# Adaptive-norm transformer block with S5 scan, attention and gated feed-forward

A Trainium2 kernel in Tile, and a series of changes to it. Each change is traced through the code, then its result is given.

The kernel streams weight tiles through `raw` on the SP queue, splits all but those of `wada` and `wg2` into `whi` and `wlo`, and multiplies these on TensorE into two `acc` PSUM tiles. Modulation columns come from `ada_block` generators. They are interleaved with `u_units`, which builds the SSM input, and with `tab_gen`, which builds the SSM tables. During the `qkv`, `z` and `wout` matmuls, `step()` gives one turn to `ada` and to the generator at the front of each of four `lanes`: SSM batches and tables in lanes 0 and 1, attention work in lanes 2 and 3. Small PSUM tiles rotate through three `ms` slots and large SBUF tiles through seven `s8` slots. Tracked accesses order producers and consumers, slots of one tag are taken in code order, and only SP is put under `tc.manual_schedule`.

## The kernel

This version passes the check below.

~~~python
import math
from contextlib import ExitStack
import concourse.bass as bass
import concourse.tile as tile
from concourse import mybir
F32 = mybir.dt.float32
F32R = mybir.dt.float32r
I32 = mybir.dt.int32
AF = mybir.ActivationFunctionType
ALU = mybir.AluOpType
AX = mybir.AxisListType
PSUM = bass.MemoryType.PSUM
D = 2048
HID = 5632
NB_F = HID // 512
EPS = 1e-6
LA = 2
NHL = 3
HP = 400
NTAB = 6
COLS = {}
_w = 0
for _n, _k in (("c", 16), ("w1", 16), ("w2", 16), ("bsh1", 16), ("bsc1", 16), ("bsh2", 16), ("bsc2", 16),
               ("wq", 1), ("wk", 1), ("are", 32), ("aim", 32), ("ldt", 32), ("d", 32), ("id", 128)):
    COLS[_n] = (_w, _w + _k)
    _w += _k
NSM = _w
def body(tc, sm, tabs, bc, brow, x, wada, wg2, win, wglu, wout, wgate, wup, wdown, out):
    nc = tc.nc
    V, A, PE, G, SP = nc.vector, nc.scalar, nc.tensor, nc.gpsimd, nc.sync
    es = ExitStack()
    pool = lambda name, bufs=1, **k: es.enter_context(tc.tile_pool(name=name, bufs=bufs, **k))
    const = pool("const")
    ring = pool("ring")
    act = pool("act")
    xp = pool("xp")
    acc_p = pool("accp", space=PSUM)
    ms_p = pool("msp", space=PSUM)
    def acc(shape, name="acc"):
        return acc_p.tile(shape, F32, name=name, tag="acc", bufs=2)
    def ms(shape, name="ms"):
        return ms_p.tile(shape, F32, name=name, tag="ms", bufs=3)
    smt = const.tile([128, NSM], F32, name="smt")
    A.dma_start(smt, sm)
    col = lambda n: smt[:, COLS[n][0]:COLS[n][1]]
    ident = col("id")
    ones = const.tile([128, 128], F32, name="ones")
    V.memset(ones, 1.0)
    def rsqrt(pool_, v, n, tag):
        y = pool_.tile([128, n], F32, name="rsy" + tag)
        t = pool_.tile([128, n], F32, name="rst" + tag)
        V.tensor_scalar(out=y.bitcast(I32), in0=v.bitcast(I32), scalar1=1, scalar2=None, op0=ALU.arith_shift_right)
        V.tensor_scalar(out=y.bitcast(I32), in0=y.bitcast(I32), scalar1=-1, scalar2=0x5F3759DF, op0=ALU.mult, op1=ALU.add)
        for _ in range(4):
            V.tensor_tensor(out=t, in0=y, in1=y, op=ALU.mult)
            V.tensor_tensor(out=t, in0=t, in1=v, op=ALU.mult)
            V.tensor_scalar(out=t, in0=t, scalar1=-0.5, scalar2=1.5, op0=ALU.mult, op1=ALU.add)
            V.tensor_tensor(out=y, in0=y, in1=t, op=ALU.mult)
        return y
    es.enter_context(tc.manual_schedule(engines={mybir.EngineType.SP}))
    def load(src):
        raw = ring.tile([128, 2, 512], F32, name="raw", bufs=6)
        SP.dma_start(raw.rearrange("p k n -> p (k n)"), src)
        return raw
    order = [win[b, kg * 2 + hf] for kg in range(4) for hf in range(2) for b in range(2)]
    for b in range(2):
        order += [win[blk, hf] for blk in (2 + b, 4 + b, 6 + b) for hf in range(8)]
    order += [wglu[nb, hf] for nb in range(2) for hf in range(4)]
    order += [wout[nb, hf] for nb, hfs in ((0, range(4)), (1, range(4)), (0, range(4, 6)), (1, range(4, 6)),
                                           (0, range(6, 8)), (1, range(6, 8)), (2, range(8)), (3, range(8))) for hf in hfs]
    order += [w[nb, hf] for nb in range(NB_F) for w in (wgate, wup) for hf in range(8)]
    order += [wdown[nb, hf] for nb in range(4) for hf in range(22)]
    order.reverse()
    ready = []
    def ahead(n):
        while len(ready) < n and order:
            raw = load(order.pop())
            hi = ring.tile([128, 2, 512], F32R, name="whi", bufs=NHL)
            lo = ring.tile([128, 2, 512], F32R, name="wlo", bufs=NHL)
            with tc.high_priority(offset=HP):
                A.copy(hi, raw)
                V.tensor_tensor(out=lo, in0=raw, in1=hi.bitcast(F32), op=ALU.subtract)
            ready.append((hi, lo))
    def take():
        ahead(LA)
        return ready.pop(0)
    def split(dst, src):
        A.copy(dst[:, :, 0], src)
        V.tensor_tensor(out=dst[:, :, 1], in0=src, in1=dst[:, :, 0].bitcast(F32), op=ALU.subtract)
    def mm_tok(ps, lhs, hl, j, first, last):
        hi, lo = hl
        for t in range(2):
            for n, (a, w) in enumerate(((0, hi), (0, lo), (1, hi))):
                PE.matmul(ps[:, t], lhsT=lhs(a, t), rhs=w[:, j], start=first and n == 0, stop=last and n == 2)
    s1 = ExitStack()
    sp1 = lambda name, bufs=1, **k: s1.enter_context(tc.tile_pool(name=name, bufs=bufs, **k))
    p1 = sp1("p1")
    p2 = sp1("p2")
    P8 = lambda shape, name, dt=F32: p2.tile(shape, dt, name=name, tag="s8", bufs=7)
    P4 = lambda shape, name, dt=F32: p2.tile(shape, dt, name=name, tag="s4", bufs=4)
    T4 = lambda shape, name: p2.tile(shape, F32, name=name, tag="t4", bufs=2)
    T2 = lambda shape, name: p2.tile(shape, F32, name=name, tag="t2", bufs=2)
    def WK(name):
        w = p2.tile([128, 3, 512], F32, name=name, tag="wk", bufs=2)
        def part(i, *shape):
            n = math.prod(shape)
            names = "abcd"[:len(shape)]
            v = w[:, i, 0:n]
            return v.rearrange(f"p ({' '.join(names)}) -> p {' '.join(names)}", **dict(zip(names, shape)))
        return part
    sc_t = p1.tile([128, 16], F32, name="sct")
    cs = const.tile([128, 16], F32, name="cs")
    A.activation(sc_t, col("c"), AF.Tanh, scale=0.5)
    V.tensor_scalar(out=sc_t, in0=sc_t, scalar1=0.5, scalar2=0.5, op0=ALU.mult, op1=ALU.add)
    V.tensor_tensor(out=cs, in0=sc_t, in1=col("c"), op=ALU.mult)
    c32 = p1.tile([128, 16, 32], F32, name="c32")
    V.memset(c32, 0.0)
    V.tensor_copy(c32[:, :, 0], cs)
    gcol = {n: const.tile([128, 16], F32, name=n) for n in ("g1", "sh1", "g2", "sh2")}
    gate1 = {}
    def ada_block(blk):
        ps = ms_p.tile([128, 512], F32, name="ada", bufs=1)
        for h in range(8):
            wt = load(wada[blk, h])
            for j in range(2):
                kc = h * 2 + j
                q = kc % 4
                PE.matmul(ps[32 * q:32 * q + 32], lhsT=c32[:, kc], rhs=wt[:, j], start=kc < 4, stop=kc >= 12)
            if h < 7:
                yield
        with tc.high_priority(offset=HP):
            kind, b = divmod(blk, 4)
            ev = T2([128, 512], "adaev")
            A.copy(ev, ps)
            cols = slice(b * 4, b * 4 + 4)
            if kind == 2:
                if b == 0:
                    gate1["t"] = P8([128, D], "gate1")
                G.dma_start(ev[1:2], brow[0:1, b * 512:(b + 1) * 512])
                pb = ms([128, 512], "adab")
                PE.matmul(pb, lhsT=ones, rhs=ev, start=True, stop=True)
                A.copy(gate1["t"][:, b * 512:(b + 1) * 512], pb)
            else:
                pc = ms([128, 4], "adac")
                for j in range(4):
                    PE.matmul(pc[:, j:j + 1], lhsT=ev[:, j * 128:(j + 1) * 128], rhs=ones[:, 0:1], start=True, stop=True)
                if kind in (0, 3):
                    n, bn = ("sh1", "bsh1") if kind == 0 else ("sh2", "bsh2")
                    V.tensor_tensor(out=gcol[n][:, cols], in0=pc, in1=col(bn)[:, cols], op=ALU.add)
                else:
                    n, bn, wn = ("g1", "bsc1", "w1") if kind == 1 else ("g2", "bsc2", "w2")
                    V.tensor_tensor(out=gcol[n][:, cols], in0=pc, in1=col(bn)[:, cols], op=ALU.add)
                    V.scalar_tensor_tensor(out=gcol[n][:, cols], in0=gcol[n][:, cols], scalar=1.0, in1=col(wn)[:, cols],
                                           op0=ALU.add, op1=ALU.mult)
        yield
    def ada_stream(blks):
        for b in blks:
            yield from ada_block(b)
    ada = ada_stream([12, 13, 14, 15, 16, 17, 18, 19, 8, 9, 10, 11])
    xt = [xp.tile([128, D], F32, name=f"x{t}", tag="x", bufs=2) for t in range(2)]
    for t in range(2):
        A.dma_start(xt[t], x[t])
    xnT = []
    def x_norm():
        ss1 = p1.tile([128, 2], F32, name="ss1")
        for t in range(2):
            junk = P8([128, D], "junk")
            A.activation(junk, xt[t], AF.Square, accum_out=ss1[:, t:t + 1])
            yield
        V.tensor_scalar(out=ss1, in0=ss1, scalar1=1.0 / D, scalar2=EPS, op0=ALU.mult, op1=ALU.add)
        rs1 = rsqrt(p1, ss1, 2, "a")
        yield
        V.tensor_scalar(out=xt[0], in0=xt[0], scalar1=rs1[:, 0:1], scalar2=None, op0=ALU.mult)
        A.mul(xt[1], xt[1], rs1[:, 1:2])
        yield
        for h in range(2):
            xn = P8([128, 8, 256], f"xnT{h}")
            for q in range(4):
                ps = ms([128, 2, 256], "tp")
                for k in range(2):
                    kc = h * 8 + q * 2 + k
                    for t in range(2):
                        PE.transpose(ps[:, k, t * 128:(t + 1) * 128], xt[t][:, kc * 128:(kc + 1) * 128], ident)
                (A.copy if q % 2 else V.tensor_copy)(xn[:, 2 * q:2 * q + 2], ps)
                if q % 2:
                    yield
            xnT.append(xn)
    def SC(n, w=32):
        return p1.tile([128, w], F32, name="ss_" + n)
    def tt(o, a, b, op):
        V.tensor_tensor(out=o, in0=a, in1=b, op=op)
    def ts(o, a, s1_, s2_, o0, o1=None):
        if o1 is None:
            V.tensor_scalar(out=o, in0=a, scalar1=s1_, scalar2=None, op0=o0)
        else:
            V.tensor_scalar(out=o, in0=a, scalar1=s1_, scalar2=s2_, op0=o0, op1=o1)
    dt_ = SC("dt"); ard = SC("ard"); th = SC("th"); tmpa = SC("ta"); tmpb = SC("tb"); tmpc = SC("tc"); tmpd = SC("td")
    pw = p1.tile([128, 5, 3, 32], F32, name="pw")
    rho4 = SC("rho4")
    el = p1.tile([128, 6, 2, 32], F32, name="el")
    bct = P8([128, 4, 32, 16], "bct")
    def s5_consts():
        MAGIC = 12582912.0
        stt = lambda o, a_, sc, b_, o0, o1: V.scalar_tensor_tensor(out=o, in0=a_, scalar=sc, in1=b_, op0=o0, op1=o1)
        def horner(o, x, cs_):
            ts(o, x, cs_[-1], None, ALU.mult)
            for c_ in cs_[-2:0:-1]:
                stt(o, o, c_, x, ALU.add, ALU.mult)
            ts(o, o, cs_[0], None, ALU.add)
        fact = math.factorial
        ki = p1.tile([128, 32], I32, name="ki")
        def vexp(o, x, kf, r):
            ts(r, x, -87.3, 88.7, ALU.max, ALU.min)
            ts(kf, r, 1.0 / math.log(2.0), MAGIC, ALU.mult, ALU.add)
            ts(kf, kf, MAGIC, None, ALU.subtract)
            for cst in (0.693359375, math.log(2.0) - 0.693359375):
                stt(r, kf, -cst, r, ALU.mult, ALU.add)
            ts(ki, kf, 127.0, 8388608.0, ALU.add, ALU.mult)
            horner(o, r, [1.0 / fact(n) for n in range(9)])
            tt(o, o, ki.bitcast(F32), ALU.mult)
            stt(o, x, -87.3, o, ALU.is_ge, ALU.mult)
        yield
        vexp(dt_, col("ldt"), tmpa, tmpb)
        tt(ard, col("are"), dt_, ALU.mult)
        tt(th, col("aim"), dt_, ALU.mult)
        yield
        vexp(tmpa, ard, tmpb, tmpc)
        tt(rho4, tmpa, tmpa, ALU.mult)
        tt(rho4, rho4, rho4, ALU.mult)
        yield
        C1 = 6.28125
        C2 = 0.001934051513671875
        C3 = 2 * math.pi - C1 - C2
        ts(tmpb, th, 1.0 / (2 * math.pi), MAGIC, ALU.mult, ALU.add)
        ts(tmpb, tmpb, MAGIC, None, ALU.subtract)
        for cst in (C1, C2, C3):
            stt(th, tmpb, -cst, th, ALU.mult, ALU.add)
        ts(th, th, 0.5, None, ALU.mult)
        tt(tmpc, th, th, ALU.mult)
        horner(tmpb, tmpc, [(-1.0) ** n / fact(2 * n + 1) for n in range(8)])
        tt(tmpb, tmpb, th, ALU.mult)
        yield
        horner(tmpd, tmpc, [(-1.0) ** n / fact(2 * n) for n in range(9)])
        tt(tmpc, tmpb, tmpb, ALU.mult)
        tt(tmpb, tmpb, tmpd, ALU.mult)
        ts(tmpb, tmpb, 2.0, None, ALU.mult)
        ts(tmpc, tmpc, -2.0, 1.0, ALU.mult, ALU.add)
        yield
        V.memset(pw[:, 0, 0], 1.0)
        V.memset(pw[:, 0, 1], 0.0)
        tt(pw[:, 1, 0], tmpa, tmpc, ALU.mult)
        tt(pw[:, 1, 1], tmpa, tmpb, ALU.mult)
        def csq(ore, oim, re, im):
            tt(tmpd, re, im, ALU.mult)
            tt(dt_, im, im, ALU.mult)
            tt(ard, re, re, ALU.mult)
            tt(ore, ard, dt_, ALU.subtract)
            ts(oim, tmpd, 2.0, None, ALU.mult)
        csq(pw[:, 2, 0], pw[:, 2, 1], pw[:, 1, 0], pw[:, 1, 1])
        tt(tmpd, pw[:, 2, 0], pw[:, 1, 0], ALU.mult)
        tt(dt_, pw[:, 2, 1], pw[:, 1, 1], ALU.mult)
        tt(pw[:, 3, 0], tmpd, dt_, ALU.subtract)
        tt(tmpd, pw[:, 2, 0], pw[:, 1, 1], ALU.mult)
        tt(dt_, pw[:, 2, 1], pw[:, 1, 0], ALU.mult)
        tt(pw[:, 3, 1], tmpd, dt_, ALU.add)
        yield
        csq(pw[:, 4, 0], pw[:, 4, 1], pw[:, 2, 0], pw[:, 2, 1])
        ts(pw[:, :, 2], pw[:, :, 1], -1.0, None, ALU.mult)
        csq(th, tmpa, tmpc, tmpb)
        yield
        csq(el[:, 0, 0], el[:, 0, 1], th, tmpa)
        for l in range(5):
            csq(el[:, l + 1, 0], el[:, l + 1, 1], el[:, l, 0], el[:, l, 1])
        yield
        zr = SC("zr"); zi = SC("zi")
        tt(tmpa, col("are"), col("are"), ALU.mult)
        tt(tmpb, col("aim"), col("aim"), ALU.mult)
        tt(tmpa, tmpa, tmpb, ALU.add)
        V.reciprocal(tmpa, tmpa)
        ts(tmpb, pw[:, 1, 0], -1.0, None, ALU.add)
        tt(zr, tmpb, col("are"), ALU.mult)
        tt(tmpc, pw[:, 1, 1], col("aim"), ALU.mult)
        tt(zr, zr, tmpc, ALU.add)
        tt(zr, zr, tmpa, ALU.mult)
        yield
        tt(zi, pw[:, 1, 1], col("are"), ALU.mult)
        tt(tmpc, tmpb, col("aim"), ALU.mult)
        tt(zi, zi, tmpc, ALU.subtract)
        tt(zi, zi, tmpa, ALU.mult)
        yield
        ts(bct[:, 3], bct[:, 3], -1.0, None, ALU.mult)
        b16 = lambda a: a.unsqueeze(2).to_broadcast([128, 32, 16])
        bb0 = T4([128, 2, 32, 16], "bb0")
        bb1 = T4([128, 2, 32, 16], "bb1")
        yield
        for e in range(2):
            tt(bb0[:, e], bct[:, e], b16(zr), ALU.mult)
            tt(bb1[:, e], bct[:, e], b16(zi), ALU.mult)
        tt(bct[:, 0], bb0[:, 0], bb1[:, 1], ALU.subtract)
        tt(bct[:, 1], bb0[:, 1], bb1[:, 0], ALU.add)
    HV = ((slice(0, 64), slice(0, 16)), (slice(64, 128), slice(16, 32)))
    wv_t, te_t = {}, {}
    te_x = {}
    def te_for(m):
        if m not in (4, 5):
            return P4([128, 1024], "te")
        if m == 4:
            te_x[0] = xp.tile([128, 2, 1024], F32, name="te45", tag="x", bufs=2)
        return te_x[0][:, m - 4]
    def ssm_tables(m):
        pr = slice(4 * m, 4 * m + 4)
        Bm = bct[:, 0:2, pr]
        Cm = bct[:, 2:4, pr]
        wv = P8([128, 2, 4, 2, 4, 32], f"wv")
        te = te_for(m)
        wv_t[m], te_t[m] = wv, te
        wst = T4([128, 4, 2, 4, 32], "wst")
        G.memset(wst, 0.0)
        for e in range(2):
            for ps_, cs_ in HV:
                V.tensor_copy(wst[ps_, :, e, 3, cs_], Bm[ps_, e])
        wk = WK("wkt")
        ta, tb = wk(0, 2, 4, 3, 16), wk(1, 2, 4, 3, 16)
        for e in range(2):
            Bb = Bm[:, e].unsqueeze(2).to_broadcast([128, 4, 3, 16])
            for dst, r in ((ta, 0), (tb, 1)):
                pb = pw[:, 1:4, r, pr].rearrange("p k q -> p q k").unsqueeze(3).to_broadcast([128, 4, 3, 16])
                tt(dst[:, e], pb, Bb, ALU.mult)
        for ps_, cs_ in HV:
            tt(wst[ps_, :, 0, 0:3, cs_], ta[ps_, 0, :, ::-1], tb[ps_, 1, :, ::-1], ALU.subtract)
            tt(wst[ps_, :, 1, 0:3, cs_], ta[ps_, 1, :, ::-1], tb[ps_, 0, :, ::-1], ALU.add)
        yield
        for h in range(2):
            ps = ms([128, 4, 128], "wtp")
            for q2 in range(2):
                for e in range(2):
                    PE.transpose(ps[:, q2 * 2 + e], wst[:, h * 2 + q2, e].rearrange("p i c -> p (i c)"), ident)
            A.copy(wv[:, 0, 2 * h:2 * h + 2].rearrange("p q e i c -> p (q e) (i c)"), ps)
        c0 = wk(2, 4, 2, 32)
        G.memset(c0, 0.0)
        for ps_, cs_ in HV:
            for e in range(2):
                V.tensor_copy(c0[ps_, :, e, cs_], Cm[ps_, e])
        yield
        pk = ms([128, 4, 32], "pk")
        for Q in range(4):
            for e in range(2):
                PE.matmul(pk[:, Q], lhsT=wst[:, Q, e].rearrange("p i c -> p (i c)"), rhs=c0[:, Q, e], start=e == 0, stop=e == 1)
        T = te[:, 0:512].rearrange("p (q r c) -> p q r c", q=4, r=4)
        A.copy(T[:, :, 3], pk)
        Vt = wv[:, 1]
        G.memset(Vt, 0.0)
        va, vb = wk(0, 2, 4, 4, 16), wk(1, 2, 4, 4, 16)
        for e in range(2):
            Cb = Cm[:, e].unsqueeze(2).to_broadcast([128, 4, 4, 16])
            for dst, r in ((va, 0), (vb, 2)):
                pb = pw[:, 1:5, r, pr].rearrange("p k q -> p q k").unsqueeze(3).to_broadcast([128, 4, 4, 16])
                tt(dst[:, e], pb, Cb, ALU.mult)
        for ps_, cs_ in HV:
            tt(Vt[ps_, :, 0, :, cs_], va[ps_, 0], vb[ps_, 1], ALU.subtract)
            tt(Vt[ps_, :, 1, :, cs_], va[ps_, 1], vb[ps_, 0], ALU.add)
        yield
        G.memset(T[:, :, 0:3], 0.0)
        for Q in range(4):
            V.scalar_tensor_tensor(out=T[96:128, Q, 3], in0=ident[96:128, 96:128], scalar=col("d")[96:128, 4 * m + Q:4 * m + Q + 1],
                                   in1=T[96:128, Q, 3], op0=ALU.mult, op1=ALU.add)
        for i in range(3):
            V.tensor_copy(T[32 * i:32 * i + 32, :, 2], T[32 * i + 32:32 * i + 64, :, 3])
        V.tensor_copy(T[0:64, :, 1], T[64:128, :, 3])
        V.tensor_copy(T[0:32, :, 0], T[96:128, :, 3])
        yield
        E = te[:, 512:1024].rearrange("p (e q j) -> p e q j", e=2, q=4)
        V.memset(E[:, 0, :, 0:1], 1.0)
        V.memset(E[:, 1, :, 0:1], 0.0)
        ea, eb = wk(0, 2, 4, 32), wk(1, 2, 4, 32)
        for l in range(6):
            n = 1 << l
            for dst, r in ((ea, 0), (eb, 1)):
                f = el[:, l, r, pr].unsqueeze(1).unsqueeze(3).to_broadcast([128, 2, 4, n])
                tt(dst[:, :, :, 0:n], E[:, :, :, 0:n], f, ALU.mult)
            tt(E[:, 0, :, n:2 * n], ea[:, 0, :, 0:n], eb[:, 1, :, 0:n], ALU.subtract)
            tt(E[:, 1, :, n:2 * n], ea[:, 1, :, 0:n], eb[:, 0, :, 0:n], ALU.add)
    uacc = [acc([128, 4, 256], f"uacc{i}") for i in range(2)]
    hT = []
    def make_h(kg):
        tmp = T4([128, 4, 256], "htmp")
        for k in range(4):
            kc = kg * 4 + k
            ts(tmp[:, k], xnT[kc // 8][:, kc % 8], gcol["g1"][:, kc:kc + 1], gcol["sh1"][:, kc:kc + 1], ALU.mult, ALU.add)
        h = act.tile([128, 4, 2, 256], F32R, name="hT", tag="act", bufs=4)
        split(h, tmp)
        hT.append(h)
    def u_units(kg):
        h = hT[kg]
        for hf in range(2):
            for b in range(2):
                hl = take()
                for j in range(2):
                    k = hf * 2 + j
                    for c in range(4):
                        w = slice(c * 128, c * 128 + 128)
                        for n, (wt, a) in enumerate(((hl[0], 0), (hl[0], 1), (hl[1], 0))):
                            PE.matmul(uacc[b][:, c], lhsT=wt[:, j, w], rhs=h[:, k, a], start=(kg == 0 and k == 0 and n == 0 and c % 2 == 0),
                                      stop=(kg == 3 and k == 3 and n == 2), skip_group_check=True)
                        if c % 2:
                            yield
    def start():
        a, b = x_norm(), s5_consts()
        while next(a, 0) is None:
            next(b, None)
            yield
        yield
        yield from b
    def tabs_early():
        yield from st_
        for m in range(NTAB):
            while m == 5 and len(hT) < 4:
                yield
            yield from ssm_tables(m)
    st_ = start()
    tab_gen = tabs_early()
    for n, _ in enumerate(ada_stream([0, 4])):
        if n >= 2 and n % 2 == 0:
            next(st_)
        if n == 15:
            SP.dma_start(bct.rearrange("p a b c -> p (a b c)"), bc)
    while len(xnT) < 2:
        next(st_)
    for kg in range(4):
        with tc.high_priority(offset=HP):
            make_h(kg)
        ahead(NHL)
        a_ = ada_stream([kg + 1, kg + 5]) if kg < 3 else ada
        u_ = u_units(kg)
        for n, _ in enumerate(u_):
            next(a_, None)
            next(tab_gen, None)
    U = xp.tile([128, 8, 4, 64], F32, name="U", tag="x", bufs=2)
    for b in range(2):
        for Q in range(4):
            for i in range(4):
                src = uacc[b][32 * Q:32 * Q + 32].rearrange("p m (j i) -> p m i j", i=4)[:, :, i]
                (A.copy if (Q * 4 + i) % 2 else V.tensor_copy)(U[32 * i:32 * i + 32, 4 * b:4 * b + 4, Q], src)
    yT = [P8([128, 4, 2, 256], f"yT{i}", F32R) for i in range(2)]
    def ssm_batch(m):
        wv, te = wv_t[m], te_t[m]
        Vt = wv[:, 1]
        T = te[:, 0:512].rearrange("p (q r c) -> p q r c", q=4, r=4)
        E = te[:, 512:1024].rearrange("p (e q j) -> p e q j", e=2, q=4)
        S = ms([128, 2, 4, 64], "S")
        for Q in range(4):
            for e in range(2):
                PE.matmul(S[:, e, Q], lhsT=wv[:, 0, Q, e].rearrange("p i c -> p (i c)"), rhs=U[:, m, Q], start=True, stop=True)
        wk = WK("wks")
        a, b, s = (wk(i, 2, 4, 64) for i in range(3))
        A.copy(s, S)
        yield
        Er = E[:, 0].unsqueeze(1).to_broadcast([128, 2, 4, 64])
        Ei = E[:, 1].unsqueeze(1).to_broadcast([128, 2, 4, 64])
        tt(a, s, Er, ALU.mult)
        tt(b, s, Ei, ALU.mult)
        tt(s[:, 0], a[:, 0], b[:, 1], ALU.add)
        tt(s[:, 1], a[:, 1], b[:, 0], ALU.subtract)
        yield
        g, a2, b2 = a, b, s
        for e in range(2):
            for Q in range(4):
                V.tensor_tensor_scan(out=g[:, e, Q], data0=rho4[:, 4 * m + Q:4 * m + Q + 1].to_broadcast([128, 64]), data1=s[:, e, Q],
                                     initial=0.0, op0=ALU.mult, op1=ALU.add)
        tt(a2, g, Er, ALU.mult)
        tt(b2, g, Ei, ALU.mult)
        hp = g
        V.memset(hp[:, :, :, 0:1], 0.0)
        tt(hp[:, 0, :, 1:64], a2[:, 0, :, 0:63], b2[:, 1, :, 0:63], ALU.subtract)
        tt(hp[:, 1, :, 1:64], a2[:, 1, :, 0:63], b2[:, 0, :, 0:63], ALU.add)
        yield
        yield
        y = ms([128, 4, 64], "y")
        for Q in range(4):
            yq = y[32 * Q:32 * Q + 32]
            for r in range(4):
                PE.matmul(yq[:, r], lhsT=T[:, Q, r], rhs=U[:, m, Q], start=r == 0, stop=False, skip_group_check=True,
                          tile_position=(0, 32 * Q))
            for r in range(4):
                for e in range(2):
                    PE.matmul(yq[:, r], lhsT=Vt[:, Q, e, r], rhs=hp[:, e, Q], start=False, stop=e == 1, skip_group_check=True,
                              tile_position=(0, 32 * Q))
        ysb, t1 = wk(1, 64, 4), wk(2, 64, 4)
        A.copy(ysb, y.rearrange("p r j -> p j r"))
        A.activation(t1, ysb, AF.Square)
        yield
        ts(t1, t1, 0.044715, 1.0, ALU.mult, ALU.add)
        tt(t1, t1, ysb, ALU.mult)
        A.activation(t1, t1, AF.Tanh, scale=math.sqrt(2.0 / math.pi))
        yield
        V.scalar_tensor_tensor(out=ysb, in0=t1, scalar=1.0, in1=ysb, op0=ALU.add, op1=ALU.mult)
        dst = yT[m // 4][:, m % 4]
        yf = ysb.rearrange("p j r -> p (j r)")
        A.mul(dst[:, 0], yf, 0.5)
        V.scalar_tensor_tensor(out=dst[:, 1], in0=yf, scalar=0.5, in1=dst[:, 0].bitcast(F32), op0=ALU.mult, op1=ALU.subtract)
    dct = p1.tile([128, 2, 384], F32, name="dct")
    G.dma_start(dct.rearrange("p a n -> p (a n)"), tabs)
    wqs = p1.tile([128, 1], F32, name="wqs")
    ts(wqs, col("wq"), 128.0 ** -0.5, None, ALU.mult)
    vt = P8([128, 2, 2, 512], "vt")
    qkT, mixA = {}, {}
    def qk_post(b, which, ps):
        sq = T4([128, 2, 4, 128], "sq")
        psv = ps.rearrange("p t (h e) -> p t h e", h=4)
        A.activation(sq, psv, AF.Square)
        ssq = p2.tile([128, 8], F32, name="ssq", bufs=2)
        V.tensor_reduce(out=ssq, in_=sq.rearrange("p t h e -> p (t h) e"), axis=AX.X, op=ALU.add)
        ts(ssq, ssq, 1.0 / 128, EPS, ALU.mult, ALU.add)
        r = rsqrt(p2, ssq, 8, "q")
        yield
        qn = T4([128, 2, 4, 128], "qn")
        tt(qn.rearrange("p t h e -> p (t h) e"), psv.rearrange("p t h e -> p (t h) e"),
           r.unsqueeze(2).to_broadcast([128, 8, 128]), ALU.mult)
        yield
        if which == 0:
            qkT[b] = P8([128, 2, 4, 256], f"qkT")
        for hh in range(2):
            tp = ms([128, 2, 256], "qtp")
            for h2 in range(2):
                for t in range(2):
                    PE.transpose(tp[:, h2, t * 128:(t + 1) * 128], qn[:, t, hh * 2 + h2], ident)
            A.activation(qkT[b][:, which, 2 * hh:2 * hh + 2], tp, AF.Copy, scale=(wqs if which == 0 else col("wk"))[:, 0:1])
    def head(b, h):
        if b not in mixA:
            mixA[b] = P8([128, 4, 2, 256], f"mixA", F32R)
        q, k = qkT[b][:, 0, h], qkT[b][:, 1, h]
        S = ms([128, 384], "sc")
        PE.matmul(S[:, 0:128], lhsT=q[:, 0:128], rhs=k[:, 0:128], start=True, stop=True)
        PE.matmul(S[:, 128:384], lhsT=q[:, 128:256], rhs=k, start=True, stop=True)
        yield
        if b == 1 and h % 2:
            wk = WK("wkh")
            sb, e = wk(0, 384), wk(1, 384)
        else:
            hd = p2.tile([128, 2, 384], F32, name="hd", bufs=1)
            sb, e = hd[:, 0], hd[:, 1]
        V.scalar_tensor_tensor(out=sb, in0=dct[:, 0], scalar=2.0 ** -(4 * b + h + 1), in1=S, op0=ALU.mult, op1=ALU.add)
        st = p2.tile([128, 4], F32, name="ast", bufs=3)
        parts = (slice(0, 128), slice(128, 384))
        for t in range(2):
            V.tensor_reduce(out=st[:, t:t + 1], in_=sb[:, parts[t]], axis=AX.X, op=ALU.max)
        ts(st[:, 0:2], st[:, 0:2], -1.0, None, ALU.mult)
        yield
        for t in range(2):
            A.activation(e[:, parts[t]], sb[:, parts[t]], AF.Exp, bias=st[:, t:t + 1])
        yield
        for t in range(2):
            V.scalar_tensor_tensor(out=sb[:, parts[t]], in0=e[:, parts[t]], scalar=1.0, in1=dct[:, 1, parts[t]], op0=ALU.mult,
                                   op1=ALU.mult, accum_out=st[:, 2 + t:3 + t])
        V.reciprocal(st[:, 2:4], st[:, 2:4])
        for t in range(2):
            A.mul(e[:, parts[t]], sb[:, parts[t]], st[:, 2 + t:3 + t])
        yield
        tp = ms([128, 384], "ptp")
        PE.transpose(tp[:, 0:128], e[:, 0:128], ident)
        PE.transpose(tp[:, 128:256], e[:, 128:256], ident)
        PE.transpose(tp[:, 256:384], e[:, 256:384], ident)
        pT = sb
        A.copy(pT, tp)
        yield
        o = ms([128, 256], "ao")
        hs = slice(h * 128, h * 128 + 128)
        PE.matmul(o, lhsT=vt[:, b, 0, hs], rhs=pT[:, 0:256], start=True, stop=False)
        PE.matmul(o[:, 128:256], lhsT=vt[:, b, 1, hs], rhs=pT[:, 256:384], start=False, stop=True)
        yield
        A.copy(mixA[b][:, h, 0], o)
        V.tensor_tensor(out=mixA[b][:, h, 1], in0=o, in1=mixA[b][:, h, 0].bitcast(F32), op=ALU.subtract)
    lanes = [[], [], [], []]
    def advance():
        for ln in lanes:
            while ln:
                try:
                    next(ln[0])
                    break
                except StopIteration:
                    ln.pop(0)
    def flush(which):
        while any(lanes[i] for i in which):
            for i in which:
                while lanes[i]:
                    try:
                        next(lanes[i][0])
                        break
                    except StopIteration:
                        lanes[i].pop(0)
    def step():
        next(ada, None)
        advance()
    for _ in tab_gen:
        pass
    for m in (0, 2, 4, 6, 1, 3, 5, 7):
        lanes[m % 2].append(ssm_batch(m))
    lanes[0].insert(2, ssm_tables(6))
    lanes[1].insert(3, ssm_tables(7))
    for b in range(2):
        for which, blk in ((0, 2 + b), (1, 4 + b), (2, 6 + b)):
            ps = acc([128, 2, 512], "qkv")
            for hf in range(8):
                hl = take()
                for j in range(2):
                    kc = hf * 2 + j
                    mm_tok(ps, lambda a, t: hT[kc // 4][:, kc % 4, a, t * 128:(t + 1) * 128], hl, j, kc == 0, kc == 15)
                step()
            if which < 2:
                lanes[3].append(qk_post(b, which, ps))
            else:
                flush([2, 3])
                A.copy(vt[:, b], ps)
                for h in range(4):
                    lanes[2 + h % 2 * b].append(head(b, h))
    mix = []
    flush([0, 1])
    for nb in range(2):
        z = acc([128, 4, 256], "z")
        for hf in range(4):
            hl = take()
            for j in range(2):
                kc = hf * 2 + j
                for c in range(4):
                    w = slice(c * 128, c * 128 + 128)
                    for n, (wt, a) in enumerate(((hl[0], 0), (hl[0], 1), (hl[1], 0))):
                        PE.matmul(z[:, c], lhsT=wt[:, j, w], rhs=yT[kc // 4][:, kc % 4, a], start=(kc == 0 and n == 0 and c % 2 == 0),
                                  stop=(kc == 7 and n == 2), skip_group_check=True)
            step()
        th_ = T4([128, 4, 256], "zth")
        A.activation(th_, z, AF.Tanh, scale=0.5)
        yy = T4([128, 4, 256], "zy")
        tt(yy, yT[nb][:, :, 0].bitcast(F32), yT[nb][:, :, 1].bitcast(F32), ALU.add)
        V.scalar_tensor_tensor(out=yy, in0=th_, scalar=1.0, in1=yy, op0=ALU.add, op1=ALU.mult)
        mt = act.tile([128, 4, 2, 256], F32R, name="mixS", tag="act", bufs=4)
        A.mul(mt[:, :, 0], yy, 0.5)
        V.scalar_tensor_tensor(out=mt[:, :, 1], in0=yy, scalar=0.5, in1=mt[:, :, 0].bitcast(F32), op0=ALU.mult, op1=ALU.subtract)
        mix.append(mt)
    x1 = [xp.tile([128, D], F32, name=f"x1{t}", tag="x", bufs=2) for t in range(2)]
    ss2 = const.tile([128, 2, 4], F32, name="ss2")
    def wout_part(ps, nb, hfs):
        for hf in hfs:
            hl = take()
            for j in range(2):
                kc = hf * 2 + j
                src = mix[kc // 4]
                mm_tok(ps, lambda a, t: src[:, kc % 4, a, t * 128:(t + 1) * 128], hl, j, kc == 0, kc == 15)
            step()
    def wout_post(ps, nb):
        ns = slice(nb * 512, nb * 512 + 512)
        for t in range(2):
            tmp = T2([128, 512], "xg")
            tt(tmp, ps[:, t], gate1["t"][:, ns], ALU.mult)
            tt(x1[t][:, ns], tmp, x1[t][:, ns], ALU.add)
            j2 = T2([128, 512], "xsq")
            A.activation(j2, x1[t][:, ns], AF.Square, accum_out=ss2[:, t, nb:nb + 1])
    ps0 = acc([128, 2, 512], "wo")
    wout_part(ps0, 0, range(0, 4))
    ps1 = acc([128, 2, 512], "wo")
    wout_part(ps1, 1, range(0, 4))
    flush([2, 3])
    mix += [mixA[0], mixA[1]]
    for t in range(2):
        G.dma_start(x1[t], x[t])
    wout_part(ps0, 0, range(4, 6))
    wout_part(ps1, 1, range(4, 6))
    wout_part(ps0, 0, range(6, 8))
    wout_post(ps0, 0)
    wout_part(ps1, 1, range(6, 8))
    wout_post(ps1, 1)
    for _ in ada:
        pass
    for nb in (2, 3):
        ps = acc([128, 2, 512], "wo")
        wout_part(ps, nb, range(8))
        wout_post(ps, nb)
    sst = const.tile([128, 2], F32, name="sst")
    V.tensor_reduce(out=sst, in_=ss2, axis=AX.X, op=ALU.add)
    ts(sst, sst, 1.0 / D, EPS, ALU.mult, ALU.add)
    rs2 = rsqrt(const, sst, 2, "b")
    h2T = []
    for kg in range(4):
        xn = T4([128, 2, 512], "xn2")
        for t in range(2):
            ts(xn[:, t], x1[t][:, kg * 512:(kg + 1) * 512], rs2[:, t:t + 1], None, ALU.mult)
        h = act.tile([128, 4, 2, 256], F32R, name="h2T", tag="act", bufs=4)
        for k2 in range(2):
            tp = ms([128, 2, 256], "xtp")
            for k in range(2):
                for t in range(2):
                    PE.transpose(tp[:, k, t * 128:(t + 1) * 128], xn[:, t, (k2 * 2 + k) * 128:(k2 * 2 + k + 1) * 128], ident)
            for k in range(2):
                kl = k2 * 2 + k
                kc = kg * 4 + kl
                f = T2([128, 256], "h2f")
                ts(f, tp[:, k], gcol["g2"][:, kc:kc + 1], gcol["sh2"][:, kc:kc + 1], ALU.mult, ALU.add)
                A.copy(h[:, kl, 0], f)
                tt(h[:, kl, 1], f, h[:, kl, 0].bitcast(F32), ALU.subtract)
        h2T.append(h)
    s1.close()
    s2 = ExitStack()
    f1 = s2.enter_context(tc.tile_pool(name="f1", bufs=1, reuse_waits="tile"))
    aT = []
    gate2 = f1.tile([128, D], F32, name="gate2")
    V.memset(gate2, 0.0)
    G.dma_start(gate2[0:1], brow[1:2])
    g2q = [(b, k) for b in range(2) for k in range(16)]
    def g2step():
        if not g2q:
            return
        b, k = g2q.pop(0)
        wt = load(wg2[b, k]).rearrange("p k n -> p (k n)")
        g = gate2[:, b * 1024:(b + 1) * 1024]
        V.scalar_tensor_tensor(out=g, in0=wt, scalar=cs[:, k:k + 1], in1=g, op0=ALU.mult, op1=ALU.add)
    def g2fin():
        for j in range(4):
            pb = ms([128, 512], "g2b")
            PE.matmul(pb, lhsT=ones, rhs=gate2[:, j * 512:(j + 1) * 512], start=True, stop=True)
            A.copy(gate2[:, j * 512:(j + 1) * 512], pb)
    for nb in range(NB_F):
        pss = []
        for wsrc in (wgate, wup):
            ps = acc([128, 2, 512], "ff")
            for hf in range(8):
                hl = take()
                for j in range(2):
                    kc = hf * 2 + j
                    mm_tok(ps, lambda a, t: h2T[kc // 4][:, kc % 4, a, t * 128:(t + 1) * 128], hl, j, kc == 0, kc == 15)
                if hf % 4 == 3 and nb >= 1:
                    g2step()
            pss.append(ps)
            if len(pss) == 1:
                sg = f1.tile([128, 2, 512], F32, name="sg", tag="sg", bufs=2)
                A.activation(sg, ps, AF.Silu)
        tt(sg, sg, pss[1], ALU.mult)
        if nb < NB_F - 1:
            at = f1.tile([128, 4, 2, 256], F32R, name="aT", tag="aT", bufs=NB_F - 1)
        else:
            at = act.tile([128, 4, 2, 256], F32R, name="aT", tag="act", bufs=4)
        for k2 in range(2):
            tp = ms([128, 2, 256], "atp")
            for k in range(2):
                for t in range(2):
                    PE.transpose(tp[:, k, t * 128:(t + 1) * 128], sg[:, t, (k2 * 2 + k) * 128:(k2 * 2 + k + 1) * 128], ident)
            split(at[:, 2 * k2:2 * k2 + 2], tp)
        aT.append(at)
    while g2q:
        g2step()
    g2fin()
    for nb in range(4):
        ps = acc([128, 2, 512], "dn")
        ns = slice(nb * 512, nb * 512 + 512)
        for hf in range(22):
            hl = take()
            for j in range(2):
                kc = hf * 2 + j
                mm_tok(ps, lambda a, t: aT[kc // 4][:, kc % 4, a, t * 128:(t + 1) * 128], hl, j, kc == 0, kc == 43)
        for t in range(2):
            o = f1.tile([128, 512], F32, name="o", tag="sg", bufs=2)
            tt(o, ps[:, t], gate2[:, ns], ALU.mult)
            tt(o, o, x1[t][:, ns], ALU.add)
            A.dma_start(out[t, :, ns], o)
    s2.close()
    es.close()
def layout(inputs):
    import numpy as np
    f = lambda n: np.ascontiguousarray(inputs[n]).astype(np.float32, copy=False)
    ca = np.ascontiguousarray
    def tiles(w):
        K, N = w.shape
        return ca(w.reshape(K // 256, 2, 128, N // 512, 512).transpose(3, 0, 2, 1, 4).reshape(N // 512, K // 256, 128, 1024))
    colv = lambda v: v.reshape(-1, 128).T
    wada, bada = f("w_ada")[0], f("b_ada")[0].reshape(6, D)
    pairs = lambda a: a.reshape(32, 2, 64).transpose(1, 2, 0).reshape(128, 32)
    parts = {"c": colv(f("c")[0]), "w1": colv(f("norm1_w")[0]), "w2": colv(f("norm2_w")[0]),
             "bsh1": colv(bada[0]), "bsc1": colv(bada[1]), "bsh2": colv(bada[3]), "bsc2": colv(bada[4]),
             "wq": f("q_norm_w")[0][:, None], "wk": f("k_norm_w")[0][:, None],
             "are": pairs(f("ssm_a_re")[0]), "aim": pairs(f("ssm_a_im")[0]),
             "ldt": pairs(np.broadcast_to(f("ssm_log_dt")[0][:, None], (64, 64))),
             "d": np.tile(f("ssm_d")[0].reshape(32, 32).T, (4, 1)),
             "id": np.eye(128, dtype=np.float32)}
    sm = np.zeros((128, NSM), np.float32)
    for n, (a, b) in COLS.items():
        sm[:, a:b] = parts[n]
    bl = lambda a: a.reshape(32, 2, 64, 16).transpose(1, 2, 0, 3).reshape(128, 512)
    cl = lambda a: a.reshape(32, 2, 16, 64).transpose(1, 3, 0, 2).reshape(128, 512)
    bc = np.concatenate([bl(f("ssm_b_re")[0]), bl(f("ssm_b_im")[0]), cl(f("ssm_c_re")[0]), cl(f("ssm_c_im")[0])], 1)
    d = np.arange(256)[:, None] - np.arange(256)[None, :]
    mult = ((d >= 0) & (d <= 128)).astype(np.float32) + ((d >= 0) & (d % 4 == 0)) + ((d >= 0) & (d % 16 == 0))
    dist = np.where(mult > 0, -d, -1e36).astype(np.float32)
    mult = mult.astype(np.float32)
    pk = lambda a: np.concatenate([a[:128, :128], a[128:]], 1)
    tabs = np.concatenate([pk(dist), pk(mult)], 1)
    wa = tiles(wada[:, :5 * D])
    wg2 = ca(wada[:, 5 * D:].reshape(16, 128, 2, 1024).transpose(2, 0, 1, 3))
    return {"sm": sm, "tabs": ca(tabs), "bc": ca(bc), "brow": ca(bada[[2, 5]]), "x": f("x")[0].reshape(2, 128, D),
            "wada": wa, "wg2": wg2, "win": tiles(f("w_in")[0]), "wglu": tiles(f("ssm_w_glu")[0]), "wout": tiles(f("w_out")[0]),
            "wgate": tiles(f("w_ffn_gate")[0]), "wup": tiles(f("w_ffn_up")[0]), "wdown": tiles(f("w_ffn_down")[0])}
def program(arrays):
    import concourse.bacc as bacc
    nc = bacc.Bacc("TRN2", target_bir_lowering=False, num_devices=1)
    aps = {k: nc.dram_tensor(k, v.shape, F32, kind="ExternalInput").ap() for k, v in arrays.items()}
    out = nc.dram_tensor("out", (2, 128, D), F32, kind="ExternalOutput").ap()
    with tile.TileContext(nc) as tc:
        body(tc, out=out, **aps)
    return nc
def kernel(**inputs):
    from concourse.bass_utils import run_bass_kernel_spmd as run
    arrays = layout(inputs)
    nc = program(arrays)
    r = run(nc, [arrays], core_ids=[0])
    return r.results[0]["out"].reshape(1, 256, D)
~~~

## The check

Each version is built for the chip and then run in the instruction-level simulator with its race detector on. The run must end, and the outputs must be finite and agree with the reference within bounds. A version can fail by a data race (a PSUM bank conflict among them), a semaphore race, a deadlock, NaN or inf, wrong values, a read of memory that it has not written, or a refusal by the build. The simulator fills memory that was never written with NaN and refuses most reads of bytes that still belong to an earlier tile. Tile gives a tile its slot at its first write; tiles of one tag take their slots in the order in which the code first writes them, while other ready work may be reordered; a deadlock over slots is found when the kernel is built.

## Change 1, to the kernel above

~~~diff
--- before.py
+++ after.py
@@ -434,7 +434,8 @@
         u_ = u_units(kg)
         for n, _ in enumerate(u_):
             next(a_, None)
-            next(tab_gen, None)
+            if kg >= 1 or n >= 8:
+                next(tab_gen, None)
     U = xp.tile([128, 8, 4, 64], F32, name="U", tag="x", bufs=2)
     for b in range(2):
         for Q in range(4):
@@ -451,14 +452,13 @@
         for Q in range(4):
             for e in range(2):
                 PE.matmul(S[:, e, Q], lhsT=wv[:, 0, Q, e].rearrange("p i c -> p (i c)"), rhs=U[:, m, Q], start=True, stop=True)
+        yield
+        Er = E[:, 0].unsqueeze(1).to_broadcast([128, 2, 4, 64])
+        Ei = E[:, 1].unsqueeze(1).to_broadcast([128, 2, 4, 64])
         wk = WK("wks")
         a, b, s = (wk(i, 2, 4, 64) for i in range(3))
-        A.copy(s, S)
-        yield
-        Er = E[:, 0].unsqueeze(1).to_broadcast([128, 2, 4, 64])
-        Ei = E[:, 1].unsqueeze(1).to_broadcast([128, 2, 4, 64])
-        tt(a, s, Er, ALU.mult)
-        tt(b, s, Ei, ALU.mult)
+        tt(a, S, Er, ALU.mult)
+        tt(b, S, Ei, ALU.mult)
         tt(s[:, 0], a[:, 0], b[:, 1], ALU.add)
         tt(s[:, 1], a[:, 1], b[:, 0], ALU.subtract)
         yield
~~~

The change gives `tab_gen` no turn in the first eight steps of `kg` 0, and makes `ssm_batch` multiply straight from PSUM tile `S` after a `yield`, without the copy into `s`. Two things are to be checked: whether `S` can hold its `ms` slot across the `yield` without blocking work its readers need, and whether the later `tab_gen` still first-writes its `s8` and `x` tiles in an order whose slots come free.

`S = ms([128, 2, 4, 64], "S")` takes one of three `ms` slots. Its readers, the products into `a` and `b`, run one turn later and need `E`, complete before the batch starts, and a `wk` slot; lanes 0 and 1 keep one `wk` tile each, against two slots. A batch still has six yields, so both lanes hold an `S` across steps 1 to 2, 7 to 8 and 23 to 24. An `ada` block ends at every eighth step, and its `adac` tile makes three. The first `head` starts at step 25. Three tiles fit three slots.

`st_` uses three `tab_gen` turns, so table m writes its `wv` at turn 5 + 4m. With 8 turns in `kg` 0, tables 1 to 4 fall in `kg` 1, after `make_h(1)` ended `xnT[0]`. `bct`, `xnT[1]` and five `wv` then fill seven `s8` slots. Table 5 waits on `len(hT) < 4`, so its `wv` follows `make_h(3)`, the last reader of `xnT[1]`. `te45` takes an `x` slot after `x_norm` finished with `xt`, and `U` the other.

Verdict: it passes the check.

Result: the version passed the check.

## Change 2, to the kernel above

~~~diff
--- before.py
+++ after.py
@@ -57,7 +57,7 @@
             V.tensor_scalar(out=t, in0=t, scalar1=-0.5, scalar2=1.5, op0=ALU.mult, op1=ALU.add)
             V.tensor_tensor(out=y, in0=y, in1=t, op=ALU.mult)
         return y
-    es.enter_context(tc.manual_schedule(engines={mybir.EngineType.SP}))
+    es.enter_context(tc.manual_schedule(engines=None))
     def load(src):
         raw = ring.tile([128, 2, 512], F32, name="raw", bufs=6)
         SP.dma_start(raw.rearrange("p k n -> p (k n)"), src)
@@ -607,7 +607,7 @@
                     mm_tok(ps, lambda a, t: hT[kc // 4][:, kc % 4, a, t * 128:(t + 1) * 128], hl, j, kc == 0, kc == 15)
                 step()
             if which < 2:
-                lanes[3].append(qk_post(b, which, ps))
+                lanes[2].append(qk_post(b, which, ps))
             else:
                 flush([2, 3])
                 A.copy(vt[:, b], ps)
~~~

The change passes `engines=None` instead of the SP set to `tc.manual_schedule`, and queues `qk_post` in `lanes[2]` instead of `lanes[3]`. Two things are to be checked: whether each `qkv` tile's readers in `qk_post` can run before a later tile needs its `acc` slot, and whether under `engines=None` no engine waits for a slot whose release stands behind that wait.

`acc` has two slots, and the first two `qkv` tiles of each `b` are released by `qk_post`: `A.activation(sq, psv, AF.Square)` and the product into `qn`. At `b` 0 lane 2 is clear, so the first post reads at steps 9 and 10, and the third tile, begun after step 16, finds a slot. Then four `head(0, h)` enter lane 2, each with six yields. At `b` 1 the posts queue behind 24 head turns, while the first two tiles give 16. The third tile's first matmul precedes both posts in the code, with both slots held.

`engines=None` leaves no engine out of the manual schedule, so each issues in code order. TensorE stops at that matmul. The next lane turn is the fifth part of `head(0, 2)`, whose `PE.transpose(tp[:, 0:128], e[:, 0:128], ident)` stands behind it. ScalarE's `A.copy(pT, tp)` waits for the transpose, and the first post's `Square` stands behind that copy. The matmul waits for a slot that this post must release, so the circle is closed. The stalled matmuls keep `whi` and `wlo`, the six `raw` slots fill, and SP stops too.

Verdict: it deadlocks.

Result: the version deadlocked.

~~~text
DeadlockException: Deadlock detected!
Tile qkv_3786 (needed by I-3793, InstMatmult from kernel.py::94) is waiting for a slot of tag 'acc' of pool 'accp' (bufs=2); all of that tag's slots are held by qkv_3203, qkv_3566.
Tile raw_3885 (needed by I-3886, InstDMACopy from kernel.py::63) is waiting for a slot of tag 'raw' (without tag= or offset=, a tile's tag is its name) of pool 'ring' (bufs=6); all of that tag's slots are held by raw_3806, raw_3815, raw_3833, raw_3840, raw_3858, raw_3867.
If the tiles on a line above must be live at the same time, raise bufs= for their tag or give some of them another tag.
  line 810, in kernel: nc = program(arrays)
  line 804, in program: with tile.TileContext(nc) as tc:
~~~

## Change 3, to the kernel above

~~~diff
--- before.py
+++ after.py
@@ -485,6 +485,7 @@
                 for e in range(2):
                     PE.matmul(yq[:, r], lhsT=Vt[:, Q, e, r], rhs=hp[:, e, Q], start=False, stop=e == 1, skip_group_check=True,
                               tile_position=(0, 32 * Q))
+        yield
         ysb, t1 = wk(1, 64, 4), wk(2, 64, 4)
         A.copy(ysb, y.rearrange("p r j -> p j r"))
         A.activation(t1, ysb, AF.Square)
@@ -593,10 +594,10 @@
         advance()
     for _ in tab_gen:
         pass
-    for m in (0, 2, 4, 6, 1, 3, 5, 7):
+    for m in range(8):
+        if m >= NTAB:
+            lanes[m % 2].append(ssm_tables(m))
         lanes[m % 2].append(ssm_batch(m))
-    lanes[0].insert(2, ssm_tables(6))
-    lanes[1].insert(3, ssm_tables(7))
     for b in range(2):
         for which, blk in ((0, 2 + b), (1, 4 + b), (2, 6 + b)):
             ps = acc([128, 2, 512], "qkv")
@@ -607,7 +608,7 @@
                     mm_tok(ps, lambda a, t: hT[kc // 4][:, kc % 4, a, t * 128:(t + 1) * 128], hl, j, kc == 0, kc == 15)
                 step()
             if which < 2:
-                lanes[3].append(qk_post(b, which, ps))
+                lanes[2].append(qk_post(b, which, ps))
             else:
                 flush([2, 3])
                 A.copy(vt[:, b], ps)
~~~

The change adds a `yield` between the `y` matmuls and their evacuation, places `ssm_tables(6)` and `ssm_tables(7)` directly before their batches, and queues `qk_post` in `lanes[2]`. Two things are to be checked: whether `qk_post`, queued behind `head` generators, can release its `acc` slot for the third `qkv` tile, and whether `y` can hold its `ms` slot across the `yield` without a circular wait.

Four `head(0, h)` need 24 turns of `lanes[2]`, and the first two `qkv` tiles of `b` 1 give 16. The third tile's first matmul thus stands before both posts in the code, with both `acc` slots held. Only SP is bound to code order, so other engines may take ready work. The first post reads `psv` with `Square` into `sq` and the product into `qn`, with `ssq` and `rsqrt` between. The two `t4` slots were last held by the `wst` of tables 6 and 7, finished by their `pk` matmuls at step 24. The chain reads no `head` result and takes no `ms` slot. It runs while the matmul waits, and releases the slot.

With seven yields per batch, lanes 0 and 1 both write `y` at steps 5, 12, 19 and 30 and copy it one step later. `adac` comes only at multiples of 8, so never at steps 6, 13, 20 or 31. At step 19 one `qtp` at a time joins the two `y` tiles; at step 30 `o` of `head(0, 0)` joins them. Three tiles meet three `ms` slots, so no wait is circular.

Verdict: it passes the check.

Result: the version passed the check.

## Change 4, on top of change 3

~~~diff
--- before.py
+++ after.py
@@ -16,7 +16,7 @@
 EPS = 1e-6
 LA = 2
 NHL = 3
-HP = 400
+HP = 1
 NTAB = 6
 COLS = {}
 _w = 0
@@ -346,8 +346,6 @@
         for Q in range(4):
             for e in range(2):
                 PE.matmul(pk[:, Q], lhsT=wst[:, Q, e].rearrange("p i c -> p (i c)"), rhs=c0[:, Q, e], start=e == 0, stop=e == 1)
-        T = te[:, 0:512].rearrange("p (q r c) -> p q r c", q=4, r=4)
-        A.copy(T[:, :, 3], pk)
         Vt = wv[:, 1]
         G.memset(Vt, 0.0)
         va, vb = wk(0, 2, 4, 4, 16), wk(1, 2, 4, 4, 16)
@@ -360,10 +358,12 @@
             tt(Vt[ps_, :, 0, :, cs_], va[ps_, 0], vb[ps_, 1], ALU.subtract)
             tt(Vt[ps_, :, 1, :, cs_], va[ps_, 1], vb[ps_, 0], ALU.add)
         yield
+        T = te[:, 0:512].rearrange("p (q r c) -> p q r c", q=4, r=4)
         G.memset(T[:, :, 0:3], 0.0)
+        V.tensor_copy(T[:, :, 3], pk)
         for Q in range(4):
             V.scalar_tensor_tensor(out=T[96:128, Q, 3], in0=ident[96:128, 96:128], scalar=col("d")[96:128, 4 * m + Q:4 * m + Q + 1],
-                                   in1=T[96:128, Q, 3], op0=ALU.mult, op1=ALU.add)
+                                   in1=pk[96:128, Q], op0=ALU.mult, op1=ALU.add)
         for i in range(3):
             V.tensor_copy(T[32 * i:32 * i + 32, :, 2], T[32 * i + 32:32 * i + 64, :, 3])
         V.tensor_copy(T[0:64, :, 1], T[64:128, :, 3])
@@ -414,8 +414,6 @@
     def tabs_early():
         yield from st_
         for m in range(NTAB):
-            while m == 5 and len(hT) < 4:
-                yield
             yield from ssm_tables(m)
     st_ = start()
     tab_gen = tabs_early()
@@ -451,14 +449,13 @@
         for Q in range(4):
             for e in range(2):
                 PE.matmul(S[:, e, Q], lhsT=wv[:, 0, Q, e].rearrange("p i c -> p (i c)"), rhs=U[:, m, Q], start=True, stop=True)
+        yield
+        Er = E[:, 0].unsqueeze(1).to_broadcast([128, 2, 4, 64])
+        Ei = E[:, 1].unsqueeze(1).to_broadcast([128, 2, 4, 64])
         wk = WK("wks")
         a, b, s = (wk(i, 2, 4, 64) for i in range(3))
-        A.copy(s, S)
-        yield
-        Er = E[:, 0].unsqueeze(1).to_broadcast([128, 2, 4, 64])
-        Ei = E[:, 1].unsqueeze(1).to_broadcast([128, 2, 4, 64])
-        tt(a, s, Er, ALU.mult)
-        tt(b, s, Ei, ALU.mult)
+        tt(a, S, Er, ALU.mult)
+        tt(b, S, Ei, ALU.mult)
         tt(s[:, 0], a[:, 0], b[:, 1], ALU.add)
         tt(s[:, 1], a[:, 1], b[:, 0], ALU.subtract)
         yield
~~~

The change sets `HP` to 1, moves the reads of `pk` past a `yield` and onto VectorE, drops the `m == 5` wait, and lets `ssm_batch` read `S` from PSUM. Two things are to be checked: whether the `wv` of table 5 can get an `s8` slot when `make_h(3)` comes later in the code, and whether `pk` and `S` can hold `ms` slots across yields without a circular wait.

Table 5 writes its `wv` at `tab_gen` turn 25, in `kg` 1, when `bct`, `xnT[1]` and five `wv` hold all seven `s8` slots. `make_h(3)`, the last reader of `xnT[1]`, stands in `kg` 3, but only SP keeps code order. It needs blocks 3 and 7, whose `adac` tiles follow table 5's two `wtp` tiles and `pk` in `ms` order. The `wtp` tiles stay, because their `A.copy` writes `wv`. `pk` takes the third slot, and its readers write `T`, which lies in `te45`, an `x` tile. So `pk` is released, the `adac` tiles pass through its slot, `make_h(3)` runs, and `wv` gets the slot of `xnT[1]`.

In lanes 0 and 1 pairs of `S` are held after steps 1, 8, 15 and 26, pairs of `pk` after step 24, and pairs of `y` after steps 5, 12, 19 and 30. The `ada` block ending at step 16 adds one tile to two `S`. At step 26 `sc` of `head(0, 0)` is still held beside two `S`; at step 30 `o` joins two `y`. The count never passes three, and every reader follows within one step.

Verdict: it passes the check.

Result: the version passed the check.

## Change 5, on top of change 4

~~~diff
--- before.py
+++ after.py
@@ -16,7 +16,7 @@
 EPS = 1e-6
 LA = 2
 NHL = 3
-HP = 1
+HP = 400
 NTAB = 6
 COLS = {}
 _w = 0
@@ -156,7 +156,7 @@
     def ada_stream(blks):
         for b in blks:
             yield from ada_block(b)
-    ada = ada_stream([12, 13, 14, 15, 16, 17, 18, 19, 8, 9, 10, 11])
+    ada = ada_stream([8, 9, 10, 11, 12, 13, 14, 15, 16, 17, 18, 19])
     xt = [xp.tile([128, D], F32, name=f"x{t}", tag="x", bufs=2) for t in range(2)]
     for t in range(2):
         A.dma_start(xt[t], x[t])
@@ -166,13 +166,10 @@
         for t in range(2):
             junk = P8([128, D], "junk")
             A.activation(junk, xt[t], AF.Square, accum_out=ss1[:, t:t + 1])
-            yield
         V.tensor_scalar(out=ss1, in0=ss1, scalar1=1.0 / D, scalar2=EPS, op0=ALU.mult, op1=ALU.add)
         rs1 = rsqrt(p1, ss1, 2, "a")
-        yield
         V.tensor_scalar(out=xt[0], in0=xt[0], scalar1=rs1[:, 0:1], scalar2=None, op0=ALU.mult)
         A.mul(xt[1], xt[1], rs1[:, 1:2])
-        yield
         for h in range(2):
             xn = P8([128, 8, 256], f"xnT{h}")
             for q in range(4):
@@ -182,8 +179,6 @@
                     for t in range(2):
                         PE.transpose(ps[:, k, t * 128:(t + 1) * 128], xt[t][:, kc * 128:(kc + 1) * 128], ident)
                 (A.copy if q % 2 else V.tensor_copy)(xn[:, 2 * q:2 * q + 2], ps)
-                if q % 2:
-                    yield
             xnT.append(xn)
     def SC(n, w=32):
         return p1.tile([128, w], F32, name="ss_" + n)
@@ -200,6 +195,7 @@
     el = p1.tile([128, 6, 2, 32], F32, name="el")
     bct = P8([128, 4, 32, 16], "bct")
     def s5_consts():
+        SP.dma_start(bct.rearrange("p a b c -> p (a b c)"), bc)
         MAGIC = 12582912.0
         stt = lambda o, a_, sc, b_, o0, o1: V.scalar_tensor_tensor(out=o, in0=a_, scalar=sc, in1=b_, op0=o0, op1=o1)
         def horner(o, x, cs_):
@@ -219,15 +215,12 @@
             horner(o, r, [1.0 / fact(n) for n in range(9)])
             tt(o, o, ki.bitcast(F32), ALU.mult)
             stt(o, x, -87.3, o, ALU.is_ge, ALU.mult)
-        yield
         vexp(dt_, col("ldt"), tmpa, tmpb)
         tt(ard, col("are"), dt_, ALU.mult)
         tt(th, col("aim"), dt_, ALU.mult)
-        yield
         vexp(tmpa, ard, tmpb, tmpc)
         tt(rho4, tmpa, tmpa, ALU.mult)
         tt(rho4, rho4, rho4, ALU.mult)
-        yield
         C1 = 6.28125
         C2 = 0.001934051513671875
         C3 = 2 * math.pi - C1 - C2
@@ -239,13 +232,11 @@
         tt(tmpc, th, th, ALU.mult)
         horner(tmpb, tmpc, [(-1.0) ** n / fact(2 * n + 1) for n in range(8)])
         tt(tmpb, tmpb, th, ALU.mult)
-        yield
         horner(tmpd, tmpc, [(-1.0) ** n / fact(2 * n) for n in range(9)])
         tt(tmpc, tmpb, tmpb, ALU.mult)
         tt(tmpb, tmpb, tmpd, ALU.mult)
         ts(tmpb, tmpb, 2.0, None, ALU.mult)
         ts(tmpc, tmpc, -2.0, 1.0, ALU.mult, ALU.add)
-        yield
         V.memset(pw[:, 0, 0], 1.0)
         V.memset(pw[:, 0, 1], 0.0)
         tt(pw[:, 1, 0], tmpa, tmpc, ALU.mult)
@@ -263,15 +254,13 @@
         tt(tmpd, pw[:, 2, 0], pw[:, 1, 1], ALU.mult)
         tt(dt_, pw[:, 2, 1], pw[:, 1, 0], ALU.mult)
         tt(pw[:, 3, 1], tmpd, dt_, ALU.add)
-        yield
         csq(pw[:, 4, 0], pw[:, 4, 1], pw[:, 2, 0], pw[:, 2, 1])
         ts(pw[:, :, 2], pw[:, :, 1], -1.0, None, ALU.mult)
+        ts(bct[:, 3], bct[:, 3], -1.0, None, ALU.mult)
         csq(th, tmpa, tmpc, tmpb)
-        yield
         csq(el[:, 0, 0], el[:, 0, 1], th, tmpa)
         for l in range(5):
             csq(el[:, l + 1, 0], el[:, l + 1, 1], el[:, l, 0], el[:, l, 1])
-        yield
         zr = SC("zr"); zi = SC("zi")
         tt(tmpa, col("are"), col("are"), ALU.mult)
         tt(tmpb, col("aim"), col("aim"), ALU.mult)
@@ -282,17 +271,13 @@
         tt(tmpc, pw[:, 1, 1], col("aim"), ALU.mult)
         tt(zr, zr, tmpc, ALU.add)
         tt(zr, zr, tmpa, ALU.mult)
-        yield
         tt(zi, pw[:, 1, 1], col("are"), ALU.mult)
         tt(tmpc, tmpb, col("aim"), ALU.mult)
         tt(zi, zi, tmpc, ALU.subtract)
         tt(zi, zi, tmpa, ALU.mult)
-        yield
-        ts(bct[:, 3], bct[:, 3], -1.0, None, ALU.mult)
         b16 = lambda a: a.unsqueeze(2).to_broadcast([128, 32, 16])
         bb0 = T4([128, 2, 32, 16], "bb0")
         bb1 = T4([128, 2, 32, 16], "bb1")
-        yield
         for e in range(2):
             tt(bb0[:, e], bct[:, e], b16(zr), ALU.mult)
             tt(bb1[:, e], bct[:, e], b16(zi), ALU.mult)
@@ -404,26 +389,14 @@
                                       stop=(kg == 3 and k == 3 and n == 2), skip_group_check=True)
                         if c % 2:
                             yield
-    def start():
-        a, b = x_norm(), s5_consts()
-        while next(a, 0) is None:
-            next(b, None)
-            yield
-        yield
-        yield from b
     def tabs_early():
-        yield from st_
         for m in range(NTAB):
             yield from ssm_tables(m)
-    st_ = start()
     tab_gen = tabs_early()
-    for n, _ in enumerate(ada_stream([0, 4])):
-        if n >= 2 and n % 2 == 0:
-            next(st_)
-        if n == 15:
-            SP.dma_start(bct.rearrange("p a b c -> p (a b c)"), bc)
-    while len(xnT) < 2:
-        next(st_)
+    for _ in ada_stream([0, 4]):
+        pass
+    x_norm()
+    s5_consts()
     for kg in range(4):
         with tc.high_priority(offset=HP):
             make_h(kg)
@@ -432,7 +405,8 @@
         u_ = u_units(kg)
         for n, _ in enumerate(u_):
             next(a_, None)
-            next(tab_gen, None)
+            if kg >= 1 or n >= 8:
+                next(tab_gen, None)
     U = xp.tile([128, 8, 4, 64], F32, name="U", tag="x", bufs=2)
     for b in range(2):
         for Q in range(4):
~~~

The change restores `HP = 400`, puts blocks 8 to 11 first in `ada`, makes `x_norm` and `s5_consts` plain calls with the `bct` load inside, and starts `tab_gen` later. Two things are to be checked: whether `gate1`, first written during `kg` 3, and the `wv` tiles can all get `s8` slots without a circular wait, and whether `x_norm` and `s5_consts` contain no remaining `yield`, so that the calls execute their bodies.

Table m now writes its `wv` at `tab_gen` turn 2 + 4m, table 5 at turn 22 in `kg` 1, with `bct`, `xnT[1]` and five `wv` in the seven `s8` slots. Its two `wtp` tiles keep two `ms` slots. `pk` is read into `te45`, so the third slot passes the `adac` tiles of blocks 6, 3 and 7. Only SP keeps code order, so `make_h(3)` runs and releases `xnT[1]`. `gate1` is next and needs a `wv` released. The `adab` tiles of blocks 8 and 9 keep two `ms` slots; the third serves `S` of batches 0 and 1, then `y` of batch 0. None of these needs `gate1`, and the `y` matmuls are the last readers of that batch's `wv`. `gate1` takes its slot. At step 23 `gate1`, `bct`, both `yT`, `qkT[0]` and the `wv` of tables 6 and 7 make seven, and `vt` follows the last reads of `bct` at step 24.

`x_norm` loses all four `yield` statements and `s5_consts` all eleven, so both calls execute. `x_norm()` appends two tiles to `xnT` before `make_h(0)`. `s5_consts()` issues the `bct` load before it negates `bct[:, 3]`, and the tracked access makes the negation wait for the load. Table 0 starts afterwards, at `n` 8 of `kg` 0.

Verdict: it passes the check.

Result: the version passed the check.

## Change 6, to the kernel above

~~~diff
--- before.py
+++ after.py
@@ -182,8 +182,6 @@
                     for t in range(2):
                         PE.transpose(ps[:, k, t * 128:(t + 1) * 128], xt[t][:, kc * 128:(kc + 1) * 128], ident)
                 (A.copy if q % 2 else V.tensor_copy)(xn[:, 2 * q:2 * q + 2], ps)
-                if q % 2:
-                    yield
             xnT.append(xn)
     def SC(n, w=32):
         return p1.tile([128, w], F32, name="ss_" + n)
@@ -200,6 +198,7 @@
     el = p1.tile([128, 6, 2, 32], F32, name="el")
     bct = P8([128, 4, 32, 16], "bct")
     def s5_consts():
+        SP.dma_start(bct.rearrange("p a b c -> p (a b c)"), bc)
         MAGIC = 12582912.0
         stt = lambda o, a_, sc, b_, o0, o1: V.scalar_tensor_tensor(out=o, in0=a_, scalar=sc, in1=b_, op0=o0, op1=o1)
         def horner(o, x, cs_):
@@ -219,7 +218,6 @@
             horner(o, r, [1.0 / fact(n) for n in range(9)])
             tt(o, o, ki.bitcast(F32), ALU.mult)
             stt(o, x, -87.3, o, ALU.is_ge, ALU.mult)
-        yield
         vexp(dt_, col("ldt"), tmpa, tmpb)
         tt(ard, col("are"), dt_, ALU.mult)
         tt(th, col("aim"), dt_, ALU.mult)
~~~

The change removes the `yield` in `x_norm`'s transpose loop and the first one in `s5_consts`, and adds a `bct` load at the start of `s5_consts`. Two things are to be checked: whether the `bct` load kept at `n == 15` comes before `bct[:, 3]` is negated, and whether `st_`, now with fewer yields, outlasts the bare `next(st_)` calls and still fills `xnT` before `make_h`.

`s5_consts` now loads `bct` on its first turn and keeps ten yields; `x_norm` still yields four times. `next(st_)` is called at `n` 2, 4, up to 14, seven times. The first four calls advance both generators. The fifth ends `x_norm` and yields without a turn for `s5_consts`. The sixth and seventh stop after `pw[:, 3, 1]` and after `csq(th, tmpa, tmpc, tmpb)`. At `n == 15` the second load writes the same `bc` data again. `ts(bct[:, 3], bct[:, 3], -1.0, None, ALU.mult)` comes four turns further on, inside `kg` 0. All three touch the same tile, so load, load and negation stay in that order, and the sign survives.

`st_` has 4 + 1 + 6 = 11 yields. Seven bare calls leave four, so none raises `StopIteration`. The fifth call appended both `xnT` tiles, so `while len(xnT) < 2` makes no call and `make_h(0)` finds its input. `tab_gen` takes the last four by `yield from`. Table 4 then writes its `wv` at turn 22 in `kg` 1, the seventh live `s8` tile, and table 5 waits for `make_h(3)`.

Verdict: it passes the check.

Result: the version passed the check.

## Change 7, on top of change 4

~~~diff
--- before.py
+++ after.py
@@ -16,7 +16,7 @@
 EPS = 1e-6
 LA = 2
 NHL = 3
-HP = 1
+HP = 400
 NTAB = 6
 COLS = {}
 _w = 0
@@ -57,7 +57,7 @@
             V.tensor_scalar(out=t, in0=t, scalar1=-0.5, scalar2=1.5, op0=ALU.mult, op1=ALU.add)
             V.tensor_tensor(out=y, in0=y, in1=t, op=ALU.mult)
         return y
-    es.enter_context(tc.manual_schedule(engines={mybir.EngineType.SP}))
+    es.enter_context(tc.manual_schedule(engines=None))
     def load(src):
         raw = ring.tile([128, 2, 512], F32, name="raw", bufs=6)
         SP.dma_start(raw.rearrange("p k n -> p (k n)"), src)
@@ -156,7 +156,7 @@
     def ada_stream(blks):
         for b in blks:
             yield from ada_block(b)
-    ada = ada_stream([12, 13, 14, 15, 16, 17, 18, 19, 8, 9, 10, 11])
+    ada = ada_stream([8, 9, 10, 11, 12, 13, 14, 15, 16, 17, 18, 19])
     xt = [xp.tile([128, D], F32, name=f"x{t}", tag="x", bufs=2) for t in range(2)]
     for t in range(2):
         A.dma_start(xt[t], x[t])
~~~

The change restores `HP = 400`, passes `engines=None` to `tc.manual_schedule`, and puts blocks 8 to 11 first in `ada`. Two things are to be checked: whether `gate1`, first written during `kg` 3, and the `wv` tiles get `s8` slots whose releases do not stand behind them in engine order, and whether `qk_post` in `lanes[2]` can release its `acc` slot before the third `qkv` tile needs it.

Table 5 writes its `wv` in `tab_gen` turns 25 and 26, in `kg` 1. By then `bct`, `xnT[1]` and the `wv` of tables 0 to 4 hold all seven `s8` slots; `xnT[0]` ended with `make_h(1)`. `bct` and the five `wv` have readers after the `kg` loop. Only `xnT[1]` could go sooner, and `make_h(3)` at the head of `kg` 3 reads it last.

`engines=None` leaves every engine in code order, whatever `HP` says. GpSimd reaches `G.memset(Vt, 0.0)` of table 5 and waits for a slot. VectorE's `tt(Vt[ps_, :, 0, :, cs_], va[ps_, 0], vb[ps_, 1], ALU.subtract)` must follow that memset. The `ts` lines of `make_h(3)` stand behind it on VectorE, so `xnT[1]` is never released and the circle is closed. Matmuls stop, `raw` fills, and SP waits as well.

Two further faults stand later in the code and are not reached. `gate1` in `kg` 3 would be an eighth `s8` tile ahead of batch 0. At `b` 1 the third `qkv` tile would precede, on TensorE, the `head` work that its two posts in `lanes[2]` queue behind.

Verdict: it deadlocks.

Result: the version deadlocked.

~~~text
DeadlockException: Deadlock detected!
Tile wv_1195 (needed by I-1264, InstMemset from kernel.py::350) is waiting for a slot of tag 's8' of pool 'p2' (bufs=7); all of that tag's slots are held by bct_111, wv_1058, wv_491, wv_628, wv_764, wv_908, xnT1_320.
Tile raw_1442 (needed by I-1443, InstDMACopy from kernel.py::63) is waiting for a slot of tag 'raw' (without tag= or offset=, a tile's tag is its name) of pool 'ring' (bufs=6); all of that tag's slots are held by raw_1330, raw_1393, raw_1399, raw_1412, raw_1422, raw_1432.
If the tiles on a line above must be live at the same time, raise bufs= for their tag or give some of them another tag.
  line 808, in kernel: nc = program(arrays)
  line 802, in program: with tile.TileContext(nc) as tc:
~~~
